# A change to a kernel

A Trainium2 kernel in raw Bass. Each change is traced through the code before it is run; then its result is given, and at the end why.

## The inputs

From the reference program:

~~~python
D_MODEL = 1024
BATCH = 1
SEQ = 512
DEPTH = 1
HEAD_DIM = 64
D_MIX = D_MODEL
RG_WIDTH = 3 * D_MIX // 8
HG_WIDTH = 3 * D_MIX // 8
SC_WIDTH = D_MIX - RG_WIDTH - HG_WIDTH
RG_HEADS = RG_WIDTH // HEAD_DIM
HG_HEADS = HG_WIDTH // HEAD_DIM
RG_CONV = 4
SC_CONV = 3
FFN_CONV = 3
RG_C = 8.0
HG_CHUNK = 64
D_FF = 2816
PLE_DIM = 256
EPS = 1e-6
PROJ_SIZES = [RG_WIDTH, RG_WIDTH,
              HG_WIDTH, HG_WIDTH, HG_WIDTH, HG_WIDTH,
              SC_WIDTH, SC_WIDTH, SC_WIDTH]
N_PROJ = sum(PROJ_SIZES)
PROJ_SPLITS = [int(s) for s in np.cumsum(PROJ_SIZES)[:-1]]
CHUNK = 64
Q_BLOCK = 128
NORM_EPS = 1e-6
MLA_HEADS = 8
MLA_Q_RANK = 384
MLA_KV_RANK = 256
MLA_NOPE = 64
MLA_ROPE = 32
MLA_QK_DIM = MLA_NOPE + MLA_ROPE
MLA_V = 64
ROPE_THETA = 10000.0
FOX_HEADS = 8
FOX_HEAD_DIM = 64
FOX_WIDTH = FOX_HEADS * FOX_HEAD_DIM
SSM_HEADS = 16
SSM_HEAD_DIM = 64
SSM_INNER = SSM_HEADS * SSM_HEAD_DIM
SSM_GROUPS = 2
SSM_STATE = 128
SSM_CONV = 4
N_BRANCH = 3
def setup_inputs(seed=0):
    out = dict(first_inputs(seed))
    for name, value in second_inputs(seed + 1).items():
        if name != "x":
            out[name + "_2"] = value
    return out
def setup_inputs(seed=0):
    import zlib
    import numpy as np
    out = dict(_drawn_inputs(seed))
    spreads = {}
    factors = {'rg_b_r': 8.0,
     'rg_b_i': 8.0,
     'mix_out_gain': 3.052,
     'norm_ffn_gain': 3.954,
     'norm_mix_g_2': 3.354,
     'b_gate_2': 8.0,
     'mla_q_norm_g_2': 8.0,
     'mla_kv_norm_g_2': 8.0,
     'mla_q_gain_2': 8.0,
     'mla_k_gain_2': 8.0,
     'fox_q_gain_2': 8.0,
     'fox_k_gain_2': 8.0,
     'ssm_conv_b_2': 22.966,
     'ssm_D_2': 200.0,
     'ssm_norm_g_2': 18.958,
     'norm_ffn_g_2': 12.221,
     'ffn_conv_b_2': 23.913}
    for name, (base, spread) in spreads.items():
        noise = np.random.default_rng([zlib.crc32(name.encode()), seed]).standard_normal(out[name].shape)
        drawn = base * np.exp(spread * noise) if base else spread * noise
        out[name] = __import__('jax').numpy.asarray(drawn.astype(out[name].dtype))
    for name, factor in factors.items():
        out[name] = (out[name] * factor).astype(out[name].dtype)
    return out
~~~

## The kernel

This version passes the check below. Parts that the changes do not touch are left out, as marked.

~~~python
from contextlib import ExitStack
import numpy as np
import concourse.bass as bass
from concourse import mybir
F32 = mybir.dt.float32
F32R = mybir.dt.float32r
I32 = mybir.dt.int32
ACT = mybir.ActivationFunctionType
ALU = mybir.AluOpType
AX = mybir.AxisListType.X
P = 128
S = 512
NT = S // P
D = 1024
KD = D // P
# ... lines 16 to 18 left out
HD = 64
RG, HG, SC = 3, 3, 2
A_U, A_GATE, B_Q, B_F, B_V, B_G, C_B, C_C, C_V = 0, 3, 6, 9, 12, 15, 18, 20, 22
N_PROJ = 24
EARLY = (0, 1, 2, 6, 7)
PLE = 256
MLA_Q, MLA_KV, ROPE = 384, 256, 32
NOPE, QK = 64, 96
# ... lines 27 to 59 left out
    for tile, name, rows, first in PARAM_ROWS:
# ... lines 61 to 64 left out
def pc(name, first=0):
    return PCOL[name, first]
# ... lines 67 to 81 left out
TILE0, CHUNK0, N_TILES = stage_bases()
# ... lines 83 to 86 left out
LEVELS = 7
def counted(names):
    return {n: i + 1 for i, n in enumerate(names.split())}
SMALL_W = 80
# ... lines 91 to 97 stand in the diff
TWO_PI_PARTS = [6.28125, 0.0019340515136718750, 1.255665914e-06]
PI_BELOW = 3.1415925
ROUNDING = 12582912.0
def inv_freq():
    inv = (1.0 / (np.float32(10000.0) ** (np.arange(0, ROPE, 2, dtype=np.float32) / np.float32(ROPE)))).astype(np.float32)
    return np.ascontiguousarray(np.concatenate([inv, inv])[:, None])
LOG_EXP = "natural_log_exp_and_others"
# ... lines 105 to 111 stand in the diff
STREAMED = ("ffn1", "final", "ffn2")
SQ_BASE = {name: sum(n for m, n in NORMS[:i] if m not in STREAMED) for i, (name, _) in enumerate(NORMS)}
NORM_BASE = {name: sum(n for _, n in NORMS[:i]) for i, (name, _) in enumerate(NORMS)}
X_IN, X_WOUT1, X_DOWN1, X_PLE, X_WOUT2, X_DOWN2 = 0, 8, 16, 24, 32, 40
RG_DVE = counted("u b2 recurrence gated")
RG_ACT = counted("r_sigmoid sigmoids exps beta gelus")
RG_PE = counted("r_gate i_gate")
# ... lines 119 to 121 left out
def build(nc, dram, out):
    ctx = ExitStack()
    with ctx:
        def sem(name):
            return ctx.enter_context(nc.semaphore(name))
# ... lines 127 to 130 left out
            t = nc.alloc_sbuf_tensor_at(name, shape, dt, offset=place["at"])
# ... lines 132 to 135 left out
        WHI = fixed("WHI", [P, 2, WT], F32R)
        WLO = fixed("WLO", [P, 2, WT], F32R)
# ... lines 138 to 140 left out
        ONES = fixed("ONES", [P, P])
# ... lines 142 to 144 left out
        CAUSAL = fixed("CAUSAL", [P, P])
# ... lines 146 to 148 left out
        PRM = fixed("PRM", [P, 5 * P])
        EPSC = fixed("EPSC", [P, 1])
# ... lines 151 to 161 left out
        def at(name, kb, shape, dt=F32):
            return nc.alloc_sbuf_tensor_at(name, shape, dt, offset=arena + int(kb * 1024))
# ... lines 164 to 166 left out
        Z = at("Z", 0, [P, N_PROJ, S])
# ... lines 168 to 220 left out
        YFHI = at("YFHI", 0, [P, 4, S], F32R)
        YFLO = at("YFLO", 8, [P, 4, S], F32R)
        YMHI = at("YMHI", 32, [P, 4, S], F32R)
        YMLO = at("YMLO", 40, [P, 4, S], F32R)
# ... lines 225 to 251 stand in the diff
        RS2 = nc.alloc_sbuf_tensor_at("RS2", [P, 2, S], F32, offset=r_at)
        YS2HI = at("YS2HI", 48, [P, KD, S], F32R)
        YS2LO = at("YS2LO", 64, [P, KD, S], F32R)
        MGHI = at("MGHI", 80, [P, KD, S], F32R)
# ... lines 256 to 260 left out
        fsum_d = nc.dram_tensor("fsum_d", (2, 8, S), F32).ap()
        yshi_d = nc.dram_tensor("yshi_d", (P, KD, S), F32R).ap()
        yslo_d = nc.dram_tensor("yslo_d", (P, KD, S), F32R).ap()
        x_acc, s_signs = sem("x_acc"), sem("s_signs")
        ss_dve, ss_act, ss_pe = sem("ss_dve"), sem("ss_act"), sem("ss_pe")
        s_rows, s_dec, s_spill, s_pos = sem("s_rows"), sem("s_dec"), sem("s_spill"), sem("s_pos")
        s_abc = [sem("s_abc0"), sem("s_abc1")]
# ... lines 268 to 273 stand in the diff
        mp_act, mp_dve, mp_pe = sem("mp_act"), sem("mp_dve"), sem("mp_pe")
        mh_p, mh_sq, mh_free, mh_ms, mh_r, mh_qk, mh_v, mh_va = (sem(f"mh_{x}") for x in "p sq free ms r qk v va".split())
        g_sig, g_mid, g_sum, g_hi, g_lo = (sem(f"g_{x}") for x in "sig mid sum hi lo".split())
        s_oa = sem("s_oa")
        s_reload, s_fcols = sem("s_reload"), sem("s_fcols")
        PS = ctx.enter_context(nc.psum_tensor("PS", [P, 8, S], F32))
        s_raw = [sem("s_raw0"), sem("s_raw1")]
        s_hi, s_lo, s_started = sem("s_hi"), sem("s_lo"), sem("s_started")
        s_chunk, s_bank_free = sem("s_chunk"), sem("s_bank_free")
        n_sq, n_ms, n_r, n_h, n_hi, n_lo = (sem(f"n_{x}") for x in "sq ms r h hi lo".split())
        s_x, n_sum = sem("s_x"), sem("n_sum")
        s_const, s_mask, s_zeroed, s_params, s_pt, s_ptc, s_setup_a, s_setup_v = (
            sem(x) for x in "s_const s_mask s_zeroed s_params s_pt s_ptc s_setup_a s_setup_v".split())
        s_xin, s_xt, s_small = sem("s_xin"), sem("s_xt"), sem("s_small")
        rg_dve, rg_act, rg_pe = sem("rg_dve"), sem("rg_act"), sem("rg_pe")
        sc_done = sem("sc_done")
        hg_act, hg_dve, hg_pe = sem("hg_act"), sem("hg_dve"), sem("hg_pe")
        hn_sq, hn_ps, hn_l, hn_r, hn_g, hn_y, hn_hi, hn_lo = (sem(f"hn_{x}") for x in "sq ps l r g y hi lo".split())
        f_acc, f_tap, f_silu, f_prod, f_hi, f_lo = (sem(f"f_{x}") for x in "acc tap silu prod hi lo".split())
        e_hi, e_lo, e_p, e_pt, e_phi, e_plo, e_pp, e_g = (
            sem(f"e_{x}") for x in "hi lo p pt phi plo pp g".split())
        s_ot, s_oc, s_out = sem("s_ot"), sem("s_oc"), sem("s_out")
        def f32(t):
            return t.bitcast(F32)
        def wtile(tensor, slot, kts, cols, offset=0):
# ... lines 299 to 303 left out
        def _(sp):
            def load(t, slot, kts, cols, src):
                if not isinstance(t, int) or t >= 2:
                    sp.wait_ge(s_lo, t - 1)
                half = kts // 2
# ... lines 309 to 386 left out
            with sp.Fori(0, 2) as i:
                for j in range(2):
                    t, slot = i * 2 + (t0 + j), (t0 + j) % 2
# ... lines 390 to 397 left out
            with sp.Fori(1, 3) as i:
                for pair in range(2):
                    col = sp.snap(i * 512 + (pair * 256 - 512))
                    for j, b in ((0, 0), (1, 1), (2, None), (3, 2), (4, None)):
                        n = t0 + 5 * pair + j
                        t, slot = i * 10 + (n - 10), n % 2
# ... lines 404 to 421 left out
        def _(pool):
# ... lines 423 to 451 left out
            def sum_squares(name, first):
                pool.wait_ge(n_h, NORM_BASE[name])
# ... lines 454 to 466 left out
            pool.dma_start(POSI[NOPE:QK, :], dram["positions_2"].broadcast_to([ROPE, S])).then_inc(s_pos, 16)
# ... lines 468 to 471 left out
            pool.dma_start(fsum_d[0], CUM[32:40, :]).then_inc(s_rows, 16)
            pool.dma_start(fsum_d[1], SMT[32:40, 4, :]).then_inc(s_rows, 16)
# ... lines 474 to 477 left out
            with pool.Fori(0, HEADS // 2) as i:
                for b in range(2):
                    pool.wait_ge(h_dfree, i * 2 + (b + 1))
                    pool.dma_start(ABC[:, b, :], acum_d[bass.ds(i * 2 + b, 1), :].broadcast_to([P, S])).then_inc(s_abc[b], 16)
# ... lines 482 to 509 stand in the diff
            pool.wait_ge(s_spill, 32)
            pool.dma_start(YS2HI[:], yshi_d).then_inc(s_reload, 16)
            pool.dma_start(YS2LO[:], yslo_d).then_inc(s_reload, 16)
            sum_squares("ffn2", X_WOUT2)
        @block.scalar
        def _(act):
            def hi_at(t):
                act.wait_ge(s_raw[t % 2], PER_LOAD * (t // 2 + 1))
                if t:
                    act.wait_ge(s_started, t)
                act.activation(WHI[:, t % 2, :], WRAW[:, t % 2, :], ACT.Copy).then_inc(s_hi, 1)
            def hi_in_loop(i, per, t):
                act.wait_ge(s_raw[t % 2], i * (per // 2 * PER_LOAD) + PER_LOAD * (t // 2 + 1))
                act.wait_ge(s_started, i * per + t)
                act.activation(WHI[:, t % 2, :], WRAW[:, t % 2, :], ACT.Copy).then_inc(s_hi, 1)
            def norm(name, src, ready, scratch, width, to=None):
                use, first, n = NORM_USE[name], NORM_BASE[name], NORM_N[name]
                if first:
                    act.wait_ge(n_h, first)
                    act.wait_ge(n_lo, LO_BEFORE[name])
                act.preload_act_table_set(LOG_EXP)
                for c in range(0 if name in STREAMED else n):
                    act.wait_ge(*ready(c))
                    act.activation(scratch[:, c, :], src(c), ACT.Square).then_inc(n_sq, 1)
                act.wait_ge(n_ms, use + 1)
                act.activation(LNT[:], PS[:, 4, :], ACT.Ln, bias=EPSC[:, 0:1], scale=1.0 / width)
                act.drain()
                act.activation(R[:], LNT[:], ACT.Exp, scale=-0.5).then_inc(n_r, 1)
                if to is not None:
                    for c in range(n):
                        act.wait_ge(n_h, first + c + 1)
                        act.activation(to[:, c, :], scratch[:, c, :], ACT.Copy).then_inc(n_hi, 1)
# ... lines 542 to 556 left out
            def ffn(n):
                t0, c0, tap, first = TILE0[f"up{n}"], CHUNK0[f"up{n}"], FFN_TAP[n][2], (n - 1) * NF
                act.preload_act_table_set(SILU)
                bias = pc("ffn_conv_b_2")
                with act.Fori(0, NF // 2) as i:
                    def newest(c, acc, chunk):
                        act.wait_ge(s_chunk, i * 4 + (c0 + c + 1))
                        act.activation(acc, PS[:, (c0 + c) % 4, :], ACT.Identity,
                                       bias=PRM[:, bass.ds(chunk + bias, 1)] if n == 2 else 0.0,
                                       scale=PRM[:, bass.ds(chunk + tap, 1)]).then_inc(f_acc, 1)
# ... lines 567 to 575 left out
                    for m in range(2):
                        act.wait_ge(f_prod, i * 2 + (first + m + 1))
                        act.activation(FHI[:, bass.ds(i * 2 + m, 1), :], FU[:, m:m + 1, :], ACT.Copy).then_inc(f_hi, 1)
# ... lines 579 to 590 left out
            act.activation(SOFT[:, 0, :], SOFT[:, 0, :], ACT.Exp, scale=-1.0).then_inc(s_setup_a, 1)
            act.wait_ge(n_lo, KD)
            evacuate("proj1", Z, part=(0, 2))
            evacuate("proj1", Z, part=(2, 3))
            act.wait_ge(s_setup_v, 1)
            act.activation(LOWB[:, 0, :], LOWB[:, 1, :], ACT.Exp).then_inc(s_setup_a, 1)
            act.wait_ge(rg_pe, RG_PE["r_gate"])
            for c in range(RG):
# ... lines 599 to 604 stand in the diff
                last = act.activation(IG[:, c, :], PS[:, 4 + c, :], ACT.Sigmoid,
                                      bias=PRM[:, pc("rg_b_i") + c:pc("rg_b_i") + c + 1])
            last.then_inc(rg_act, 1)
            act.drain()
            for c in range(RG):
                act.activation(TH[:, c, :], RR[:, c, :], ACT.Tanh, scale=CNEG[:, 0, c:c + 1])
                act.activation(AD[:, c, :], RR[:, c, :], ACT.Exp, scale=CNEG[:, 0, c:c + 1])
                last = act.activation(Z[:, A_U + c, :], RR[:, c, :], ACT.Exp, scale=CNEG[:, 1, c:c + 1])
            last.then_inc(rg_act, 1)
            evacuate("proj1", Z, part=(4, 5))
            act.wait_ge(rg_dve, RG_DVE["b2"])
# ... lines 616 to 622 stand in the diff
            act.preload_act_table_set(LOG_EXP)
            act.wait_ge(sc_done, 1)
            act.wait_ge(rg_dve, RG_DVE["gated"])
            for k, c in enumerate(EARLY):
                act.activation(Z[:, C_B + k, :], YP[:, c, :], ACT.Square).then_inc(hn_sq, 1)
            act.wait_ge(hn_ps, 1)
            act.activation(Z[:, C_B:C_B + 4, :], PS[:, 4:8, :], ACT.Ln, bias=EPSC[:, 0:1], scale=1.0 / HD)
            act.activation(Z[:, C_B + 4, :], PS[:, 0, :], ACT.Ln, bias=EPSC[:, 0:1], scale=1.0 / HD).then_inc(hn_l, 1)
            act.drain()
            act.activation(Z[:, C_B:C_B + 5, :], Z[:, C_B:C_B + 5, :], ACT.Exp, scale=-0.5).then_inc(hn_r, 1)
            with act.Fori(0, HG) as i:
# ... lines 634 to 637 left out
                act.activation(HVS[:], Z[:, bass.ds(i + B_V, 1), :], ACT.Copy).then_inc(hg_act, 1)
                dve("qk")
                act.activation(HG_[:], HG_[:], ACT.Ln).then_inc(hg_act, 1)
                for b in range(LEVELS):
                    dve(f"d{b}")
                    act.activation(HDD[:, b % 2, :], HDD[:, b % 2, :], ACT.Exp).then_inc(hg_act, 1)
# ... lines 644 to 646 left out
                act.activation(HEGL[:], HG_[:, P - 1:S:P], ACT.Exp).then_inc(hg_act, 1)
# ... lines 648 to 652 left out
                act.activation(YP[:, bass.ds(i + RG, 1), :], PS[:, 3:4, :], ACT.Copy).then_inc(hg_act, 1)
            act.drain()
            for c in range(RG, RG + HG):
                act.activation(SQ1[:, c, :], YP[:, c, :], ACT.Square).then_inc(hn_sq, 1)
            def hi_of(order):
                for k in order:
                    c = (EARLY + (3, 4, 5))[k]
                    act.wait_ge(hn_y, k + 1)
                    act.activation(HHI[:, c, :], YP[:, c, :], ACT.Copy).then_inc(hn_hi, 1)
# ... lines 662 to 665 left out
            act.activation(SQ1[:, RG:RG + HG, :], SQ1[:, RG:RG + HG, :], ACT.Exp, scale=-0.5).then_inc(hn_r, 1)
# ... lines 667 to 670 left out
            for c in range(KD):
                act.wait_ge(s_x, X_DOWN1 + c + 1)
                act.activation(HHI[:, c, :], X[:, c, :], ACT.Copy).then_inc(e_hi, 1)
            act.wait_ge(e_pt, 1)
            act.activation(PHI[:], PS[:, 6:8, :], ACT.Copy).then_inc(e_phi, 1)
            t0, c0 = TILE0["pleproj"], CHUNK0["pleproj"]
            hi_at(t0 + 1)
            for c in range(KD):
                act.wait_ge(s_chunk, c0 + c + 1)
                act.activation(PP[:, c, :], PS[:, (c0 + c) % 4, :], ACT.Copy).then_inc(s_bank_free, 1)
            act.drain().then_inc(e_pp, 1)
            t0, c0 = TILE0["plegate"], CHUNK0["plegate"]
            for c in range(KD):
                if c % 2 == 0:
                    hi_at(t0 + c // 2 + 1)
                act.wait_ge(s_chunk, c0 + c + 1)
                if c >= 2:
                    act.wait_ge(s_x, X_PLE + c - 1)
                act.activation(PG[:, c % 2, :], PS[:, (c0 + c) % 4, :], ACT.Sigmoid).then_inc(s_bank_free, 1)
                act.drain().then_inc(e_g, 1)
            norm("final", lambda c: X[:, c, :], lambda c: (s_x, X_PLE + c + 1), NRM, D)
            norm("mix2", lambda c: X[:, c, :], lambda c: (n_h, NORM_BASE["mix2"]), NRM, D, HHI)
            t, c = TILE0["small"], CHUNK0["small"]
# ... lines 694 to 699 stand in the diff
            act.activation(SMT[0:SMALL_W, 1, :], SMT[0:SMALL_W, 0, :], ACT.Abs)
            act.drain()
            act.activation(SMT[0:SMALL_W, 1, :], SMT[0:SMALL_W, 1, :], ACT.Exp, scale=-1.0)
            act.activation(SMB[64:80, 2:3], SMB[64:80, 2:3], ACT.Exp)
            act.drain().then_inc(ss_act, 1)
            t0, c0 = TILE0["xbc"], CHUNK0["xbc"]
            w, b = pc("ssm_conv_w_2") + 3 * NXBC, pc("ssm_conv_b_2")
            with act.Fori(0, 3) as i:
                for j in range(2):
                    hi_in_loop(i, 2, t0 + j + 1)
                    for m in range(2):
                        c = 2 * j + m
                        bank = (c0 + c) % 4
                        act.wait_ge(s_chunk, i * 4 + (c0 + c + 1))
                        act.activation(XBC[:, bass.ds(i * 4 + c, 1), :], PS[:, bank:bank + 1, :], ACT.Identity,
                                       bias=PRM[:, bass.ds(i * 4 + (b + c), 1)], scale=PRM[:, bass.ds(i * 4 + (w + c), 1)]
                                       ).then_inc(x_acc, 1)
            t0, c0 = TILE0["z"], CHUNK0["z"]
            for c in range(KD):
                if c % 2 == 0:
                    hi_at(t0 + c // 2 + 1)
                if c == 0:
                    act.wait_ge(s_bank_free, 4 + c0)
# ... lines 723 to 728 left out
                act.wait_ge(s_chunk, c0 + c + 1)
                act.activation(ZS[:, c, :], PS[:, (c0 + c) % 4, :], ACT.Silu).then_inc(s_bank_free, 1)
# ... lines 731 to 742 left out
            def attention(at):
                def out_of_bank(u):
                    nk = (u % 4 + 1) * P
                    act.wait_ge(a_t, at(u + 1))
                    if u >= 2:
                        act.wait_ge(a_pv, at(u - 1))
                    act.activation(PT[:, u % 2, 0:nk], PS[:, 4 + u % 2, 0:nk], ACT.Copy).then_inc(a_pt, 1)
                for u in range(8):
                    nk = (u % 4 + 1) * P
                    act.wait_ge(a_mx, at(u + 1))
                    if u >= 2:
                        act.wait_ge(a_t, at(u - 1))
                    act.activation(PR[:, u % 2, 0:nk], PS[:, u % 4, 0:nk], ACT.Exp, bias=NMX[:, 0, u:u + 1],
                                   accum_out=NMX[:, 1, u:u + 1]).then_inc(a_exp, 1)
                    if u:
                        out_of_bank(u - 1)
                out_of_bank(7)
                act.wait_ge(a_o, at(8))
            def heads_out(hi, first):
                for c in range(4):
                    act.wait_ge(o_t, first + c + 1)
                    act.activation(hi[:, c, :], PS[:, 4 + c, :], ACT.Copy).then_inc(o_hi, 1)
                act.wait_ge(o_lo, first + 4)
            t0, c0 = TILE0["foxqk"], CHUNK0["foxqk"]
            with act.Fori(0, 2) as i:
                def root(c):
                    act.wait_ge(q_ms, i * 4 + (c + 1))
                    act.wait_ge(q_done, i * 4 + (c + 1))
                    act.activation(RF[:, c % 2, :], PS[:, 4 + c % 2, :], ACT.Ln, bias=EPSC[:, 0:1], scale=1.0 / HD)
                    act.drain()
                    act.activation(RF[:, c % 2, :], RF[:, c % 2, :], ACT.Exp, scale=-0.5).then_inc(q_r, 1)
                for j in range(2):
                    hi_in_loop(i, 2, t0 + j + 1)
                    for m in range(2):
                        c = 2 * j + m
                        bank = (c0 + c) % 4
                        act.wait_ge(s_chunk, i * 4 + (c0 + c + 1))
                        if c >= 2:
                            act.wait_ge(q_ms, i * 4 + (c - 1))
                        act.activation(SQF[:, c % 2, :], PS[:, bank, :], ACT.Square).then_inc(q_sq, 1)
                        act.activation(QKR[:, bass.ds(i * 4 + c, 1), :], PS[:, bank:bank + 1, :], ACT.Copy
                                       ).then_inc(s_bank_free, 1)
# ... lines 785 to 790 stand in the diff
                for tc in range(NT):
                    c = c0 + 4 * half + tc
                    act.wait_ge(s_chunk, c + 1)
                    act.activation(VF[:, tc, half * 256:(half + 1) * 256], PS[:, c % 4, 0:256], ACT.Copy
# ... lines 795 to 821 stand in the diff
            with act.Fori(0, 2) as i:
                for j in range(2):
                    def head(k):
                        return i * 4 + (2 * j + k)
                    def root(hh):
                        act.wait_ge(mh_ms, head(hh + 3))
# ... lines 828 to 830 left out
                        act.activation(RS2[0:QK, :, :], RS2[0:QK, :, :], ACT.Exp, scale=-0.5).then_inc(mh_r, 1)
                    hi_in_loop(i, 2, t0 + j + 1)
                    for hh in range(2):
                        act.wait_ge(mh_p, head(hh + 1))
                        act.wait_ge(mh_ms, head(hh + 1))
                        act.activation(SQM[0:QK, 2 * hh, :], PS[0:QK, 2 * hh, :], ACT.Square)
                        act.activation(SQM[0:NOPE, 2 * hh + 1, :], PS[0:NOPE, 2 * hh + 1, :], ACT.Square).then_inc(mh_sq, 1)
                        act.wait_ge(mh_qk, head(hh + 1))
                        act.activation(QR[0:QK, hh, :], PS[0:QK, 2 * hh, :], ACT.Copy)
                        act.activation(KR[0:NOPE, hh, :], PS[0:NOPE, 2 * hh + 1, :], ACT.Copy).then_inc(mh_free, 1)
                    root(0)
                    act.wait_ge(mh_v, i * 2 + (j + 1))
                    act.activation(VA[:, :, bass.ds(i * 2 * P + j * P, P)], PS[:, 7, :].rearrange("p (q n) -> p q n", n=P),
                                   ACT.Copy).then_inc(mh_va, 1)
# ... lines 845 to 850 left out
            with act.Fori(0, 2) as i:
                for pair in range(2):
                    t, c, chunk = t0 + 5 * pair, c0 + 12 * pair, 2 * pair
                    act.wait_ge(g_lo, i * 4 + (chunk + 1))
                    def sigmoids(branch, to, first):
                        for m in range(2):
                            n = c + first + m
                            act.wait_ge(s_chunk, i * 24 + (n + 1))
                            act.activation(to[:, m, :], PS[:, n % 4, :], ACT.Sigmoid,
                                           bias=PRM[:, bass.ds(i * 4 + (gate + branch * KD + chunk + m), 1)]
# ... lines 861 to 882 left out
        def _(dve):
            def lo(t, slot):
                dve.wait_ge(s_hi, t + 1)
                dve.tensor_tensor(WLO[:, slot, :], WRAW[:, slot, :], f32(WHI[:, slot, :]), ALU.subtract
                                  ).then_inc(s_lo, 1)
            def add_lo(to, a, hi_part):
                return dve.tensor_tensor(to, a, f32(hi_part), ALU.subtract)
            def stt(out, in0, scalar, in1, op0=ALU.mult, op1=ALU.mult):
                return dve.scalar_tensor_tensor(out=out, in0=in0, scalar=scalar, in1=in1, op0=op0, op1=op1)
            def norm(name, src, gain, scratch, hi_to=None, lo_to=None, out=None):
                use, n = NORM_USE[name], NORM_N[name]
                dve.wait_ge(n_r, use + 1)
                def low(c):
                    dve.wait_ge(n_hi, LO_BEFORE[name] + c + 1)
                    add_lo(lo_to[:, c, :], scratch[:, c, :], hi_to[:, c, :]).then_inc(n_lo, 1)
                for c in range(n):
                    to = scratch[:, c, :] if out is None else out(c)
                    stt(to, src(c), PRM[:, gain + c:gain + c + 1], R[:]).then_inc(n_h, 1)
                    if lo_to is not None and c:
                        low(c - 1)
                if lo_to is not None:
                    low(n - 1)
# ... lines 905 to 1013 left out
            low = PRM[:, pc("hg_lower_bounds"):pc("hg_lower_bounds") + HG]
# ... lines 1015 to 1246 left out
                    def at(b):
                        return i * 2 + (8 * g + b + 1)
# ... lines 1249 to 1291 left out
            def attend(mask, at, col):
                for u in range(8):
                    scores(mask, u, at)
                    if u >= 3:
                        output(u - 3, at, col)
                for u in (5, 6, 7):
                    output(u, at, col)
            def heads_out(hi, lo_to, first):
                for c in range(4):
                    dve.wait_ge(o_hi, first + c + 1)
                    add_lo(lo_to[:, c, :], PS[:, 4 + c, :], hi[:, c, :]).then_inc(o_lo, 1)
            dve.tensor_scalar(QKG[:, 0:1], QKG[:, 0:1], HD ** -0.5, None, ALU.mult)
            dve.tensor_scalar(QKG[:, 2:3], QKG[:, 2:3], QK ** -0.5, None, ALU.mult)
            dve.drain().then_inc(q_done, 2)
            t0, c0 = TILE0["foxqk"], CHUNK0["foxqk"]
            with dve.Fori(0, 2) as i:
                def scaled(c):
                    qk = QKR[:, bass.ds(i * 4 + c, 1), :]
                    dve.wait_ge(q_r, i * 4 + (c + 1))
                    stt(qk, qk, QKG[:, bass.ds(i, 1)], RF[:, c % 2:c % 2 + 1, :])
                    dve.drain().then_inc(q_done, 1)
                for j in range(2):
                    lo(i * 2 + (t0 + j + 1), (t0 + j + 1) % 2)
                    for c in ((0,) if j == 0 else (1, 2)):
# ... lines 1316 to 1332 stand in the diff
                dve.tensor_scalar(SW[rope, n, half:ROPE], IDENT[rope, NOPE:NOPE + half], QKG[rope, 2 + n:3 + n], None, ALU.mult)
            dve.drain().then_inc(mp_dve, 1)
            ang, cos, n, t = (ANG[rope, k, :] for k in range(4))
            dve.wait_ge(s_pos, 16)
            dve.tensor_copy(ang, POSI[rope, :])
# ... lines 1338 to 1346 left out
            for part in TWO_PI_PARTS:
                stt(ang, n, -part, ang, op1=ALU.add)
                dve.drain()
            dve.tensor_scalar(t, ang, np.pi / 2, -TWO_PI, ALU.is_gt, ALU.mult)
            dve.drain()
            stt(cos, t, np.pi / 2, ang, ALU.add, ALU.add)
            dve.drain()
# ... lines 1354 to 1359 stand in the diff
            dve.wait_ge(mp_pe, MP_PE["kswap"])
            stt(KROT[rope, :], KROT[rope, :], QKG[rope, 3:4], cos)
            dve.tensor_tensor(MR[rope, :], PS[rope, 6, :], SIN[rope, :], ALU.mult)
# ... lines 1363 to 1368 stand in the diff
                for j in range(2):
                    lo(i * 2 + (t0 + j + 1), (t0 + j + 1) % 2)
                    for hh in range(2):
                        n = i * 4 + (2 * j + hh)
                        to_q, to_k = (lambda rows_, t=t: t[rows_, bass.ds(n, 1), :] for t in (QA, KA))
# ... lines 1374 to 1388 left out
            with dve.Fori(0, 2) as i:
                for pair in range(2):
                    t, c, chunk = t0 + 5 * pair, c0 + 12 * pair, 2 * pair
                    def gated(gate, to, first):
                        for m in range(2):
                            n = c + first + m
                            dve.wait_ge(g_sig, i * 12 + (6 * pair + gate + m + 1))
                            dve.wait_ge(s_chunk, i * 24 + (n + 1))
                            dve.tensor_tensor(to[:, m, :], to[:, m, :], PS[:, n % 4, :], ALU.mult).then_inc(s_bank_free, 1)
# ... lines 1398 to 1419 left out
        def _(pe):
            def mm(out, lhsT, rhs, start=True, stop=True):
                return pe.matmul(out, lhsT, rhs, start=start, stop=stop)
# ... lines 1423 to 1432 left out
            def weights(slot, kts, cols, m, offset=0, width=P):
                hi, lo = (wtile(t, slot, kts, cols, offset) for t in (WHI, WLO))
# ... lines 1435 to 1464 left out
            def norm(name, scratch):
                use, first, n = NORM_USE[name], SQ_BASE[name], NORM_N[name]
                if use:
                    pe.wait_ge(n_r, use)
                if name in STREAMED:
                    pe.wait_ge(n_sum, STREAMED.index(name) + 1)
                    last = mm(PS[:, 4, :], ONES[:], R[:])
                else:
                    for c in range(n):
                        pe.wait_ge(n_sq, first + c + 1)
                        last = mm(PS[:, 4, :], ONES[:], scratch[:, c, :], start=c == 0, stop=c == n - 1)
                last.then_inc(n_ms, 1)
# ... lines 1477 to 1586 left out
            for g in range(2):
# ... lines 1588 to 1606 left out
                with pe.Fori(0, 4) as i:
                    for b in range(2):
                        pe.wait_ge(h_m, i * 2 + (8 * g + b + 1))
                        for q in range(NT):
                            head = bass.ds(i * P + b * HD, HD)
                            last = mm(PS[:, q, head], DM[:, b, q * P:(q + 1) * P], XD[:, q, head])
                        last.then_inc(h_y, 1)
                pe.wait_ge(ss_dve, SS_DVE[f"ysum{g}"])
                for q in range(NT):
                    for j in range(4):
# ... lines 1617 to 1623 stand in the diff
                        pe.wait_ge(a_exp, at(u - 3))
                    mm(PS[:, u % 4, 0:(qb + 1) * P], QS[0:k_rows, slot + hh, qb * P:(qb + 1) * P],
                       KS[0:k_rows, slot + hh, 0:(qb + 1) * P]).then_inc(a_s, 1)
                def weighted(u):
                    pe.wait_ge(a_pt, at(u + 1))
                    if u >= 2:
                        pe.wait_ge(a_o, at(u - 1))
                    for kb in range(u % 4 + 1):
                        last = mm(PS[:, 6 + u % 2, 0:HD], PT[:, u % 2, kb * P:(kb + 1) * P], values(kb, u // 4),
                                  start=kb == 0, stop=kb == u % 4)
                    last.then_inc(a_pv, 1)
                for u in range(4):
                    score(u)
                for u in range(8):
                    pe.wait_ge(a_exp, at(u + 1))
                    if u >= 2:
                        pe.wait_ge(a_pt, at(u - 1))
                    for kb in range(u % 4 + 1):
                        last = pe.transpose(PS[:, 4 + u % 2, kb * P:(kb + 1) * P], PR[:, u % 2, kb * P:(kb + 1) * P], IDENT[:])
                    last.then_inc(a_t, 1)
                    if u < 4:
                        score(u + 4)
                    if u:
                        weighted(u - 1)
                weighted(7)
                pe.wait_ge(a_o, at(8))
            def heads_out():
                for c in range(4):
                    for q in range(NT):
                        last = pe.transpose(PS[:, 4 + c, q * P:(q + 1) * P], OH[:, q, c * P:(c + 1) * P], IDENT[:])
                    last.then_inc(o_t, 1)
            t0, c0 = TILE0["foxqk"], CHUNK0["foxqk"]
            with pe.Fori(0, 2) as i:
                def sums(c):
                    pe.wait_ge(q_sq, i * 4 + (c + 1))
                    if c >= 2:
                        pe.wait_ge(q_r, i * 4 + (c - 1))
                    mm(PS[:, 4 + c % 2, :], BONES[:], SQF[:, c % 2, :]).then_inc(q_ms, 1)
                for j in range(2):
                    pe.wait_ge(s_lo, i * 2 + (t0 + j + 1))
                    for m in range(2):
                        c = 2 * j + m
                        pe.wait_ge(s_bank_free, i * 4 + (c0 + c + 1))
                        exact(PS[:, (c0 + c) % 4, :], *weights((t0 + j) % 2, KD, 256, m * P), *moving(HHI, HLO), KD,
                              opening=m == 0).then_inc(s_chunk, 1)
# ... lines 1669 to 1672 left out
            for half in range(2):
                t = t0 + half
                pe.wait_ge(s_lo, t + 1)
                w_hi, w_lo = weights(t % 2, KD, 256, 0, width=256)
                for tc in range(NT):
                    c, cols = c0 + 4 * half + tc, slice(tc * P, (tc + 1) * P)
# ... lines 1679 to 1695 stand in the diff
                    pe.wait_ge(s_lo, t + 1)
# ... lines 1697 to 1712 stand in the diff
                for j in range(2):
                    slot = (t0 + j) % 2
                    def head(k):
                        return i * 4 + (2 * j + k)
                    def sums(hh):
# ... lines 1718 to 1723 left out
                        mm(PS[rope, 6, :], SW[rope, 0, :], QR[rope, hh, :]).then_inc(mh_ms, 1)
# ... lines 1725 to 1735 left out
                    for tc in range(NT):
                        cols = slice(tc * P, (tc + 1) * P)
                        last = exact(PS[:, 7, cols].rearrange("p (h n) -> p h n", n=HD), lambda k: CQHI[:, 3 + k, cols],
                                     lambda k: CQLO[:, 3 + k, cols], lambda k: v_hi[:, k], lambda k: v_lo[:, k], 2)
                    last.then_inc(mh_v, 1)
                    sums(1)
            pe.wait_ge(mh_va, 5)
            pe.wait_ge(mh_r, 9)
            pe.wait_ge(mh_qk, 10)
# ... lines 1745 to 1751 stand in the diff
            pe.wait_ge(o_lo, 8)
            with pe.Fori(0, 2) as i:
                for pair in range(2):
                    t, c = t0 + 5 * pair, c0 + 12 * pair
                    plan = ((0, 0, KD, 0, (HHI, HLO)), (1, 2, KD, 0, (HHI, HLO)), (2, 4, 4, 0, (YMHI, YMLO)),
                            (2, 6, 4, 1024, (YFHI, YFLO)), (3, 8, KD, 0, (HHI, HLO)), (4, 10, KD, 0, (YS2HI, YS2LO)))
                    for j, first, kts, offset, rhs in plan:
# ... lines 1759 to 1762 left out
                        for m in range(2):
                            n = c + first + m
                            pe.wait_ge(s_bank_free, i * 24 + (n + 1))
                            exact(PS[:, n % 4, :], *weights((t + j) % 2, kts, 256, m * P, offset=offset), *moving(*rhs), kts,
                                  opening=m == 0 and offset == 0).then_inc(s_chunk, 1)
# ... lines 1768 to 1791 left out
~~~

## The check

Each version is built for the chip and then run in the instruction-level simulator with its race detector on. The run must end, and the outputs must be finite and agree with the reference within bounds. A version can fail by a data race, a semaphore race, a deadlock, NaN or inf, wrong values, a read of memory that it has not written, or a refusal by the build. The simulator fills memory that was never written with NaN and refuses most reads of bytes that still belong to an earlier tile.

## Change 1, to the kernel above

~~~diff
--- before.py
+++ after.py
@@ -91,7 +91,7 @@
 SS_DVE = counted("v dl packed tok xdw0 h0 yt0 ysum0 y0 xdw1 h1 yt1 ysum1 y1")
 SS_ACT = counted("raw e silu pexp dec bt0 bt1")
 SS_PE = counted("tok turned0 states0 yoff0 yturned0 turned1 states1 yoff1 yturned1")
-MP_ACT = counted("squares trig")
+MP_ACT = counted("trig")
 MP_DVE = counted("swaps angles krot")
 MP_PE = counted("kswap")
 TWO_PI = 2 * np.pi
@@ -105,7 +105,7 @@
 SILU = "silu_and_others"
 SIGMOID = "sigmoid_and_others"
 SMALL_LOADS = 16 * 16
-NORMS = [("mix1", 8), ("ffn1", 8), ("final", 8), ("mix2", 8), ("ssm", 8), ("mlaq", 3), ("mlakv", 2), ("ffn2", 8)]
+NORMS = [("mix1", 8), ("ffn1", 8), ("final", 8), ("mix2", 8), ("ssm", 8), ("ffn2", 8)]
 NORM_USE = {name: i for i, (name, _) in enumerate(NORMS)}
 NORM_N = dict(NORMS)
 LO_BEFORE = {name: sum(n for m, n in NORMS[:i] if m != "final") for i, (name, _) in enumerate(NORMS)}
@@ -225,27 +225,30 @@
         PR = at("PR", 16, [P, 2, S])
         PT = at("PT", 20, [P, 2, S])
         OH = at("OH", 24, [P, NT, S])
-        QS = at("QS", 76, [P, 4, S])
-        KS = at("KS", 84, [P, 4, S])
         NMX = at("NMX", 98.5, [P, 3, 8])
         QKR = at("QKR", 32, [P, 8, S])
         VF = at("VF", 48, [P, NT, S])
         SQF = at("SQF", 56, [P, 2, S])
         RF = at("RF", 60, [P, 2, S])
-        CQHI = at("CQHI", 16, [P, 5, S], F32R)
-        CQLO = at("CQLO", 26, [P, 5, S], F32R)
-        CR = at("CR", 36, [P, 5, S])
-        ANG = at("ANG", 56, [P, 4, S])
-        NC = at("NC", 84, [P, 3, S])
-        QA = at("QA", 36, [P, 8, S])
-        KA = at("KA", 52, [P, 8, S])
-        VA = at("VA", 68, [P, NT, S])
-        SQM = at("SQM", 76, [P, 4, S])
-        QR = at("QR", 84, [P, 2, S])
-        KR = at("KR", 88, [P, 2, S])
+        FQS = at("FQS", 56, [P, 4, S])
+        FKS = at("FKS", 64, [P, 4, S])
+        CR = at("CR", 16, [P, 5, S])
+        NC = at("NC", 26, [P, 3, S])
+        CQHI = at("CQHI", 72, [P, 5, S], F32R)
+        CQLO = at("CQLO", 82, [P, 5, S], F32R)
+        ANG = at("ANG", 84, [P, 4, S])
+        QA = at("QA", 32, [P, 8, S])
+        KA = at("KA", 48, [P, 8, S])
+        VA = at("VA", 64, [P, NT, S])
+        SQM = at("SQM", 16, [P, 4, S])
+        QR = at("QR", 24, [P, 2, S])
+        KR = at("KR", 28, [P, 2, S])
+        MQS = at("MQS", 72, [P, 4, S])
+        MKS = at("MKS", 80, [P, 4, S])
         CG = at("CG", 92, [P, S])
         POSI = at("POSI", 94, [P, S], I32)
         SIN = at("SIN", 94, [P, S])
+        KSQ = SIN[0:ROPE, :]
         KROT = at("KROT", 96, [P, S])
         SW = at("SW", 98, [P, 2, ROPE])
         MR = nc.alloc_sbuf_tensor_at("MR", [P, S], F32, offset=reset_at)
@@ -268,6 +271,7 @@
         h_dfree, h_d, h_e, h_m, h_y = (sem(f"h_{x}") for x in "dfree d e m y".split())
         a_s, a_mx, a_exp, a_t, a_pt, a_pv, a_o = (sem(f"a_{x}") for x in "s mx exp t pt pv o".split())
         a_ready = sem("a_ready")
+        c_sq, c_ms, c_r, c_h, c_hi, c_lo = (sem(f"c_{x}") for x in "sq ms r h hi lo".split())
         s_frow = [sem("s_frow0"), sem("s_frow1")]
         q_sq, q_ms, q_r, q_done, v_out = (sem(x) for x in "q_sq q_ms q_r q_done v_out".split())
         o_t, o_hi, o_lo = sem("o_t"), sem("o_hi"), sem("o_lo")
@@ -482,28 +486,28 @@
             pool.wait_ge(n_lo, LO_BEFORE["ssm"] + KD)
             pool.dma_start(yshi_d, YSHI[:]).then_inc(s_spill, 16)
             pool.dma_start(yslo_d, YSLO[:]).then_inc(s_spill, 16)
-            pool.memset(QS[64:96, :, :], 1.0)
-            pool.memset(KS[64:96, :, :], 1.0)
+            pool.wait_ge(q_done, 10)
+            pool.memset(FQS[64:96, :, :], 1.0)
+            pool.memset(FKS[64:96, :, :], 1.0)
             pool.drain()
             with pool.Fori(0, 2) as i:
                 for j in range(2):
                     slots = slice(2 * j, 2 * j + 2)
                     pool.wait_ge(a_s, i * 16 + (8 * j + 8))
-                    pool.wait_ge(q_done, i * 2 + (j + 7))
-                    pool.dma_start(QS[65:66, slots, :], fsum_d[0:1, bass.ds(i * 4 + 2 * j, 2), :]).then_inc(s_frow[j], 16)
-                    pool.dma_start(KS[64:65, slots, :], fsum_d[1:2, bass.ds(i * 4 + 2 * j, 2), :]).then_inc(s_frow[j], 16)
+                    pool.dma_start(FQS[65:66, slots, :], fsum_d[0:1, bass.ds(i * 4 + 2 * j, 2), :]).then_inc(s_frow[j], 16)
+                    pool.dma_start(FKS[64:65, slots, :], fsum_d[1:2, bass.ds(i * 4 + 2 * j, 2), :]).then_inc(s_frow[j], 16)
                     for hh in range(2):
                         b = slice(hh * HD, (hh + 1) * HD)
-                        for to, first in ((QS, j), (KS, 4 + j)):
+                        for to, first in ((FQS, j), (FKS, 4 + j)):
                             pool.tensor_copy(to[0:HD, 2 * j + hh:2 * j + hh + 1, :], QKR[b, bass.ds(i * 2 + first, 1), :])
                     pool.drain().then_inc(a_ready, 1)
             pool.wait_ge(mh_qk, 10)
-            pool.wait_ge(mh_ms, 10)
+            pool.wait_ge(mh_v, 4)
             with pool.Fori(0, 2) as i:
                 for j in range(2):
                     pool.wait_ge(a_s, i * 16 + (8 * j + 40))
                     for hh in range(2):
-                        for to, of in ((QS, QA), (KS, KA)):
+                        for to, of in ((MQS, QA), (MKS, KA)):
                             pool.tensor_copy(to[0:QK, 2 * j + hh:2 * j + hh + 1, :], of[0:QK, bass.ds(i * 4 + (2 * j + hh), 1), :])
                     pool.drain().then_inc(a_ready, 1)
             pool.wait_ge(a_o, 64)
@@ -599,6 +603,7 @@
                 last = act.activation(RR[:, c, :], PS[:, 4 + c, :], ACT.Sigmoid,
                                       bias=PRM[:, pc("rg_b_r") + c:pc("rg_b_r") + c + 1])
             last.then_inc(rg_act, 1)
+            act.activation(Z[:, B_F:B_F + HG, :], Z[:, B_F:B_F + HG, :], ACT.Sigmoid)
             evacuate("proj1", Z, part=(3, 4))
             act.wait_ge(rg_pe, RG_PE["i_gate"])
             for c in range(RG):
@@ -616,7 +621,6 @@
             act.activation(TH[:], TH[:], ACT.Sqrt, scale=-1.0).then_inc(rg_act, 1)
             act.activation(Z[:, A_GATE:A_GATE + RG, :], Z[:, A_GATE:A_GATE + RG, :], ACT.Gelu_apprx_tanh
                            ).then_inc(rg_act, 1)
-            act.activation(Z[:, B_F:B_F + HG, :], Z[:, B_F:B_F + HG, :], ACT.Sigmoid)
             act.activation(Z[:, B_Q:B_Q + HG, :], Z[:, B_Q:B_Q + HG, :], ACT.Silu)
             act.activation(Z[:, B_G:B_G + HG, :], Z[:, B_G:B_G + HG, :], ACT.Silu).then_inc(hn_g, 1)
             evacuate("proj1", Z, part=(5, 6))
@@ -694,6 +698,7 @@
             hi_at(t + 1)
             act.wait_ge(s_chunk, c + 1)
             act.activation(SMC[0:SMALL_W, :], PS[0:SMALL_W, c % 4, :], ACT.Copy)
+            act.activation(KSQ, PS[0:ROPE, c % 4, :], ACT.Square)
             act.activation(KROT[NOPE:QK, :], PS[0:ROPE, c % 4, :], ACT.Copy).then_inc(s_bank_free, 1)
             act.drain().then_inc(ss_act, 1)
             act.wait_ge(ss_dve, SS_DVE["v"])
@@ -785,6 +790,11 @@
                         if c:
                             root(c - 1)
                 root(3)
+            act.wait_ge(mp_dve, MP_DVE["angles"])
+            act.activation(SIN[NOPE:QK, :], ANG[NOPE:QK, 0, :], ACT.Sin)
+            act.activation(ANG[NOPE:QK, 1, :], ANG[NOPE:QK, 1, :], ACT.Sin)
+            act.drain().then_inc(mp_act, 1)
+            act.preload_act_table_set(LOG_EXP)
             t0, c0 = TILE0["foxv"], CHUNK0["foxv"]
             for half in range(2):
                 hi_at(t0 + half + 1)
@@ -795,27 +805,30 @@
                                    ).then_inc(s_bank_free, 1)
             act.drain().then_inc(v_out, 1)
             act.wait_ge(s_spill, 32)
-            with act.Fori(0, 4) as i:
-                attention(lambda k: i * 8 + k)
-            heads_out(YFHI, 0)
             t0, c0 = TILE0["mlac"], CHUNK0["mlac"]
             for c in range(5):
                 if c % 2 == 0:
                     hi_at(t0 + c // 2 + 1)
                 act.wait_ge(s_chunk, c0 + c + 1)
+                if c >= 3:
+                    act.wait_ge(c_ms, c - 2)
+                act.activation(NC[:, c % 3, :], PS[:, (c0 + c) % 4, :], ACT.Square).then_inc(c_sq, 1)
                 act.activation(CR[:, c, :], PS[:, (c0 + c) % 4, :], ACT.Copy).then_inc(s_bank_free, 1)
+            act.wait_ge(c_ms, 5)
+            act.wait_ge(n_h, NORM_BASE["ffn2"])
+            act.activation(RS2[:, 0, :], PS[:, 4, :], ACT.Ln, bias=EPSC[:, 0:1], scale=1.0 / MLA_Q)
+            act.activation(RS2[:, 1, :], PS[:, 5, :], ACT.Ln, bias=EPSC[:, 0:1], scale=1.0 / MLA_KV)
             act.drain()
-            norm("mlaq", lambda c: CR[:, c, :], lambda c: (s_chunk, c0 + 5), NC, MLA_Q, CQHI)
-            norm("mlakv", lambda c: CR[:, 3 + c, :], lambda c: (s_chunk, c0 + 5), NC, MLA_KV, CQHI[:, 3:5, :])
-            act.wait_ge(n_lo, LO_BEFORE["ffn2"])
+            act.activation(RS2[:], RS2[:], ACT.Exp, scale=-0.5).then_inc(c_r, 1)
+            for c in range(5):
+                act.wait_ge(c_h, c + 1)
+                act.activation(CQHI[:, c, :], CR[:, c, :], ACT.Copy).then_inc(c_hi, 1)
+            act.wait_ge(c_lo, 5)
+            with act.Fori(0, 4) as i:
+                attention(lambda k: i * 8 + k)
+            heads_out(YFHI, 0)
             for hh in range(2):
-                act.activation(SQM[NOPE:QK, 2 * hh + 1, :], KROT[NOPE:QK, :], ACT.Square)
-            act.drain().then_inc(mp_act, 1)
-            act.wait_ge(mp_dve, MP_DVE["angles"])
-            act.activation(SIN[NOPE:QK, :], ANG[NOPE:QK, 0, :], ACT.Sin)
-            act.activation(ANG[NOPE:QK, 1, :], ANG[NOPE:QK, 1, :], ACT.Sin)
-            act.drain().then_inc(mp_act, 1)
-            act.preload_act_table_set(LOG_EXP)
+                act.activation(SQM[NOPE:QK, 2 * hh + 1, :], KSQ, ACT.Copy)
             for credit, n in ((mh_free, 2), (mh_va, 1), (mh_r, 1)):
                 act.drain().then_inc(credit, n)
             t0 = TILE0["mlahead"]
@@ -1316,17 +1329,7 @@
                         scaled(c)
                 scaled(3)
             t0 = TILE0["foxv"]
-            for t in (t0 + 1, t0 + 2):
-                lo(t, t % 2)
-            dve.wait_ge(s_spill, 32)
-            with dve.Fori(0, 4) as i:
-                attend(CAUSAL, lambda k: i * 8 + k, lambda hh: i * P + hh * HD)
-            heads_out(YFHI, YFLO, 0)
-            t0 = TILE0["mlac"]
-            for t in (t0 + 1, t0 + 2, t0 + 3):
-                lo(t, t % 2)
-            norm("mlaq", lambda c: CR[:, c, :], pc("mla_q_norm_g_2"), NC, CQHI, CQLO)
-            norm("mlakv", lambda c: CR[:, 3 + c, :], pc("mla_kv_norm_g_2"), NC, CQHI[:, 3:5, :], CQLO[:, 3:5, :])
+            lo(t0 + 1, (t0 + 1) % 2)
             half, rope = ROPE // 2, slice(NOPE, QK)
             for n in range(2):
                 dve.tensor_scalar(SW[rope, n, 0:half], IDENT[rope, NOPE + half:QK], -1.0, QKG[rope, 2 + n:3 + n], ALU.mult, ALU.mult)
@@ -1354,6 +1357,7 @@
             for v in (ang, cos):
                 dve.tensor_scalar(v, v, PI_BELOW, -PI_BELOW, ALU.min, ALU.max)
             dve.drain().then_inc(mp_dve, 1)
+            lo(t0 + 2, (t0 + 2) % 2)
             dve.tensor_scalar(CG[0:NOPE, :], ONES[0:NOPE, 0:1].broadcast_to([NOPE, S]), QKG[0:NOPE, 2:3], None, ALU.mult)
             dve.wait_ge(mp_act, MP_ACT["trig"])
             dve.tensor_scalar(CG[rope, :], cos, QKG[rope, 2:3], None, ALU.mult)
@@ -1363,6 +1367,22 @@
             dve.drain()
             dve.tensor_tensor(KROT[rope, :], KROT[rope, :], MR[rope, :], ALU.add)
             dve.drain().then_inc(mp_dve, 1)
+            t0 = TILE0["mlac"]
+            for t in (t0 + 1, t0 + 2, t0 + 3):
+                lo(t, t % 2)
+            dve.wait_ge(c_r, 1)
+            def low(c):
+                dve.wait_ge(c_hi, c + 1)
+                add_lo(CQLO[:, c, :], CR[:, c, :], CQHI[:, c, :]).then_inc(c_lo, 1)
+            for c in range(5):
+                g = pc("mla_q_norm_g_2") + c if c < 3 else pc("mla_kv_norm_g_2") + c - 3
+                stt(CR[:, c, :], CR[:, c, :], PRM[:, g:g + 1], RS2[:, c // 3, :]).then_inc(c_h, 1)
+                if c:
+                    low(c - 1)
+            low(4)
+            with dve.Fori(0, 4) as i:
+                attend(CAUSAL, lambda k: i * 8 + k, lambda hh: i * P + hh * HD)
+            heads_out(YFHI, YFLO, 0)
             dve.drain().then_inc(mh_qk, 2)
             t0 = TILE0["mlahead"]
             with dve.Fori(0, 2) as i:
@@ -1617,7 +1637,7 @@
                         last = pe.transpose(PS[:, 4 + j, q * P:(q + 1) * P], YT[:, q, j * P:(j + 1) * P], IDENT[:])
                 last.then_inc(ss_pe, 1)
             norm("ssm", NS)
-            def attention(k_rows, slot, at, values):
+            def attention(QS, KS, k_rows, slot, at, values):
                 def score(u):
                     hh, qb = u // 4, u % 4
                     if u >= 4:
@@ -1679,17 +1699,13 @@
                     pe.wait_ge(s_bank_free, c + 1)
                     exact(PS[:, c % 4, 0:256], lambda k: HHI[:, k, cols], lambda k: HLO[:, k, cols], w_hi, w_lo, KD,
                           opening=tc == 0).then_inc(s_chunk, 1)
-            pe.wait_ge(s_bank_free, 4 + CHUNK0["mlac"])
-            pe.wait_ge(v_out, 1)
-            pe.drain().then_inc(a_s, 16)
-            with pe.Fori(0, 2) as i:
-                for j in range(2):
-                    pe.wait_ge(a_ready, i * 2 + (j + 1))
-                    pe.wait_ge(s_frow[j], i * 32 + 32)
-                    attention(HD + 2, 2 * j, lambda k: i * 16 + (8 * j + k),
-                              lambda kb, hh: VF[:, kb, bass.ds(i * 2 * P + j * P + hh * HD, HD)])
-            heads_out()
+            pe.wait_ge(mp_dve, MP_DVE["swaps"])
+            mm(PS[NOPE:QK, 6, :], SW[NOPE:QK, 1, :], KROT[NOPE:QK, :]).then_inc(mp_pe, 1)
+            pe.wait_ge(q_r, 8)
             t0, c0 = TILE0["mlac"], CHUNK0["mlac"]
+            def latent_sums(c):
+                pe.wait_ge(c_sq, c + 1)
+                mm(PS[:, 4 + c // 3, :], ONES[:], NC[:, c % 3, :], start=c in (0, 3), stop=c in (2, 4)).then_inc(c_ms, 1)
             for c in range(5):
                 t, cols = t0 + c // 2, 256 if c < 4 else 128
                 if c % 2 == 0:
@@ -1697,16 +1713,24 @@
                 pe.wait_ge(s_bank_free, c0 + c + 1)
                 exact(PS[:, (c0 + c) % 4, :], *weights(t % 2, KD, cols, (c % 2) * P), *moving(HHI, HLO), KD,
                       opening=c % 2 == 0).then_inc(s_chunk, 1)
+                if c:
+                    latent_sums(c - 1)
+            latent_sums(4)
+            pe.wait_ge(s_bank_free, 4 + CHUNK0["merge"])
+            pe.wait_ge(v_out, 1)
+            pe.wait_ge(c_r, 1)
+            pe.wait_ge(mp_dve, MP_DVE["krot"])
+            pe.drain().then_inc(a_s, 16)
+            with pe.Fori(0, 2) as i:
+                for j in range(2):
+                    pe.wait_ge(a_ready, i * 2 + (j + 1))
+                    pe.wait_ge(s_frow[j], i * 32 + 32)
+                    attention(FQS, FKS, HD + 2, 2 * j, lambda k: i * 16 + (8 * j + k),
+                              lambda kb, hh: VF[:, kb, bass.ds(i * 2 * P + j * P + hh * HD, HD)])
+            heads_out()
+            rope = slice(NOPE, QK)
             pe.wait_ge(o_lo, 4)
-            norm("mlaq", NC)
-            norm("mlakv", NC)
-            rope = slice(NOPE, QK)
-            pe.wait_ge(mp_dve, MP_DVE["swaps"])
-            mm(PS[rope, 6, :], SW[rope, 1, :], KROT[rope, :]).then_inc(mp_pe, 1)
-            pe.wait_ge(mp_dve, MP_DVE["krot"])
-            pe.wait_ge(mp_act, MP_ACT["trig"])
-            pe.wait_ge(n_lo, LO_BEFORE["ffn2"])
-            pe.wait_ge(s_bank_free, 4 + CHUNK0["merge"])
+            pe.wait_ge(c_lo, 5)
             pe.drain().then_inc(mh_ms, 2)
             t0 = TILE0["mlahead"]
             with pe.Fori(0, 2) as i:
@@ -1745,7 +1769,7 @@
             with pe.Fori(0, 2) as i:
                 for j in range(2):
                     pe.wait_ge(a_ready, i * 2 + (j + 5))
-                    attention(QK, 2 * j, lambda k: i * 16 + (8 * j + k + 32),
+                    attention(MQS, MKS, QK, 2 * j, lambda k: i * 16 + (8 * j + k + 32),
                               lambda kb, hh: VA[:, kb, bass.ds(i * 2 * P + j * P + hh * HD, HD)])
             heads_out()
             t0, c0 = TILE0["merge"], CHUNK0["merge"]
~~~

### Trace

**Step 1. Hunks in order.**
- Counters: MP_ACT becomes one event (trig=1). MP_DVE stays swaps=1, angles=2, krot=3.
- NORMS drops mlaq and mlakv, so the ffn2 base changes.
- Arena: FQS 56–64, FKS 64–72, CR 16–26, NC 26–32, CQHI 72–82, CQLO 82–92, ANG 84–92, QA 32–48, KA 48–64, VA 64–72, SQM 16–24, QR 24–28, KR 28–32, MQS 72–80, MKS 80–88 (KiB). KSQ is SIN rows 0–31.
- New semaphores c_sq, c_ms, c_r, c_h, c_hi, c_lo.
- Pool: memsets wait `q_done` 10; fox and MLA copies get their own buffers; `mh_ms` 10 becomes `mh_v` 4.
- ACT: the B_F sigmoid moves earlier; KSQ is written in the small stage; the Sin pair moves ahead of foxv; mlac and its norm move ahead of fox attention.
- DVE: after foxqk, one `lo`, then SW, angles, the second `lo`, krot, mlac los, latent norm, fox attention.
- PE: QS/KS become arguments; kswap follows foxv, then mlac with sums in banks 4 and 5, then fox attention.

**Step 2. Norm counts.** NORM_BASE["ffn2"] is 5·8 = 40 and LO_BEFORE["ffn2"] is 32 (final is excluded). Removing both latent norms from all engines keeps NORM_USE contiguous, with ffn2 at 5. SQ_BASE counts mix1, mix2 and ssm, 24. These agree.

**Step 3. Fox operand buffers.** FQS covers SQF and RF. Does the memset overtake their readers? `dve.drain().then_inc(q_done, 2)` plus eight drains in `scaled` make 10, and the last follows the last RF read. PE read SQF before `q_ms`, which precedes `q_r` and `scaled`. Closed by `pool.wait_ge(q_done, 10)`.

**Step 4. B_F sigmoid.** It now stands after `evacuate("proj1", Z, part=(2, 3))` and before part (3,4). Which part holds chunks 9–11 is in a left-out definition, and so are the DVE readers of B_F. Nothing printed decides this place.

**Step 5. Latent sums.** NC slots are c%3. At c=3 ACT waits `c_ms` 1, which PE gives in `latent_sums(0)` after chunk 1. At c=4 it waits 2. Bank 4 takes c=0,1,2 and bank 5 takes 3,4, each with one start. PE's `q_r` 8 puts the fox root reads of banks 4 and 5 first. ACT waits `c_ms` 5 before its Ln reads. Sound in itself.

**Step 6. Weight handoff around foxv, ACT side.** In foxqk, `hi_in_loop(i, 2, t0 + j + 1)` runs for i=0,1 and j=0,1. With foxqk starting at tile T, it converts T+1, T+2, T+3, T+4. Foxqk has 8 chunks at two per tile, four tiles T..T+3, so foxv starts at V=T+4. After the loop tile V is converted. Each conversion increments `s_hi` once and `lo(t)` expects `t + 1`, so `s_hi` = V+1.

After `root(3)`, ACT now executes:
`act.wait_ge(mp_dve, MP_DVE["angles"])`, that is `mp_dve` ≥ 2.
Only after the two Sin activations does it reach `for half in range(2): hi_at(t0 + half + 1)`, whose first trip converts tile V+1 and raises `s_hi` to V+2.

**Step 7. The same place, DVE side.** The foxqk loop runs `lo(i * 2 + (t0 + j + 1), ...)`, also up to tile V. After `scaled(3)` comes:
`t0 = TILE0["foxv"]`
`lo(t0 + 1, (t0 + 1) % 2)`.
`lo` begins with `dve.wait_ge(s_hi, t + 1)`, here `s_hi` ≥ V+2. The SW writes, the drain that makes `mp_dve` 1 and the angle drain that makes it 2 all stand below this call in DVE's program.

**Step 8. Can another increment free either engine?** `s_hi` is incremented in `hi_at` and `hi_in_loop`, both ACT code, and the next such instruction is behind ACT's wait on `mp_dve`. `mp_dve` is incremented by DVE drains: swaps, angles and krot, all behind DVE's `lo`. Could ACT have converted V+1 inside foxqk? The last trip, i=1, j=1, gives 2 + T + 2 = T+4 = V, so no. The hunk shows `root(3)` directly followed by the new wait, with no conversion between. The printed DVE hunk is equally contiguous.

A check against the former code: DVE ran `lo` for V+1 and V+2, and ACT's first action after the loop was `hi_at(V+1)`. Those counts match, so the tile numbering is right. DVE did the angles after its los, which ACT's then-later trig wait permitted.

The cycle is: DVE waits for ACT's conversion of V+1; ACT waits for DVE's angles, which follow that wait. No timing breaks it.

**Step 9. What the other engines do.** PE can process foxv tile V, since `s_lo` reaches V+1. Its second half waits `s_lo` V+2, which comes from the blocked `lo(V+1)`. ACT also does not evacuate foxv chunks, so `s_bank_free` stops. Pool passes `q_done` 10, does its memsets, then waits `a_s` 8, which PE gives only after mlac. Everything stops.

**Step 10. Later places, briefly.** ANG 84–92 overlaps CQLO 82–92. DVE writes CQLO after krot in its own order, and `cos` is last read before the krot drain. CQHI, 72–82, is clear of ANG. OH 24–32 overlaps CR and NC; DVE writes OH only after `low(4)` and after the `c_r` wait, which follows the PE sums. PE waits `c_r` 1 and krot before attention takes banks 4–7. MQS and MKS cover CQHI/CQLO; Pool waits `mh_v` 4, after the last printed value matmuls. No earlier fault appears here, and none of it is reached.

**Step 11. Weighing.** The wait cycle at the foxqk to foxv boundary is certain on every schedule. The B_F move rests on unseen lines and would be the only earlier risk. The forecast is that ACT stands at `mp_dve` ≥ 2 and DVE at `s_hi` ≥ V+2 for ever.

Verdict before the run: it deadlocks (chance of passing: 3 in 100).

### Result

The version failed with a data race.

~~~text
RaceCondition: Single-core race (core 0)
READ(Z_76) without proper synchronization with prior op WRITE(Z_76) which is Activation instruction #36, but this READ is only synchronized with Activation instructions through #34.
Prior Instruction I-1392 : ACT Activation wait:S[s_chunk]>=10 out=[dt.float32@Z_76_set+4608:[[12288, 128], [1, 512]]] in=[dt.float32@PS_set+512:[[4096, 128], [1, 512]], 0, 1, 0] func=ActivationFunctionType.Copy  update:S[s_bank_free]++1
Current Instruction I-1408 : ACT Activation out=[dt.float32@Z_76_set+4608:[[12288, 128], [1, 1536]]] in=[dt.float32@Z_76_set+4608:[[12288, 128], [1, 1536]], 0, 1, 0] func=ActivationFunctionType.Sigmoid 
~~~

## Trying a fix

The reader I-1408 is the moved Sigmoid: B_F is 9, so 9·512 = 4608 and its 1536 elements are chunks 9 to 11. The writer I-1392 is the Copy of chunk 9, which waits `s_chunk` ≥ 10, likely in `evacuate` part (2, 3). Both are on ACT, and queue order does not make a read after a write safe. ACT is known finished only through #34; the write is #36. Moving the Sigmoid up took it from behind the `act.drain()` after the i_gate sigmoids. An `act.drain()` directly before it supplies the completion and keeps the move. Steps 6 to 8 hold too: DVE's `lo(t0 + 1, ...)` needs ACT's conversion of V+1, which stands behind `MP_DVE["angles"]`. That conversion has to precede the wait, once only.

~~~diff
--- before.py
+++ after.py
@@ -604,4 +604,5 @@
                                       bias=PRM[:, pc("rg_b_r") + c:pc("rg_b_r") + c + 1])
             last.then_inc(rg_act, 1)
+            act.drain()
             act.activation(Z[:, B_F:B_F + HG, :], Z[:, B_F:B_F + HG, :], ACT.Sigmoid)
             evacuate("proj1", Z, part=(3, 4))
@@ -791,4 +792,5 @@
                             root(c - 1)
                 root(3)
+            hi_at(TILE0["foxv"] + 1)
             act.wait_ge(mp_dve, MP_DVE["angles"])
             act.activation(SIN[NOPE:QK, :], ANG[NOPE:QK, 0, :], ACT.Sin)
@@ -798,5 +800,6 @@
             t0, c0 = TILE0["foxv"], CHUNK0["foxv"]
             for half in range(2):
-                hi_at(t0 + half + 1)
+                if half:
+                    hi_at(t0 + half + 1)
                 for tc in range(NT):
                     c = c0 + 4 * half + tc
~~~

The drain finishes the copies of chunks 9 to 11 before the Sigmoid reads them. The hoisted `hi_at` needs only the load and PE's start of tile V, which needs nothing behind the angles; DVE then passes its `lo` and gives the angles. V+1 and V+2 are still converted once each, in order, so the `s_hi` counts stay. The remaining risk is a race in the new arena layout, where earlier tenants are partly left out. Chance of passing: 72 in 100.

The patched version passed the check.

The run confirms that both edits together pass the check; the patched version was not run on a chip. The drain cures the race by ordering completion. The hoisted conversion would break the wait cycle, but no run tested that hunk alone. That part (2, 3) holds chunk 9 was a guess at left-out lines, marked likely.

## Why change 1 failed

The rule comes from the message: queue order does not complete an earlier write for a later read on the same engine. `last.then_inc(rg_act, 1)` holds nothing back on ACT.

The Trainium skill's VectorE page calls such a read unsafe without a semaphore, yet reports stale reads gone after one intervening DVE op. Several ACT instructions intervene here, so harm on a chip is unclear.

The trace in hindsight. Step 4 went wrong. It asked only which part holds chunks 9–11 and who on DVE reads them, then said "Nothing printed decides this place." The neighbours on ACT were not examined. `N_PROJ = 24` and part bounds running up to `part=(5, 6)` suggest four chunks a part, so part (2, 3) would be 8–11, which fits the message.

Step 11 rightly called the move the only earlier risk, yet set it aside as resting on unseen lines and forecast the deadlock. The run stopped at the race on the sigmoid, which stands far earlier in ACT's program.

The cycle of steps 6 to 8 recounts correctly, but no run shows it. The patched version lacks it: `hi_at(TILE0["foxv"] + 1)` now precedes the `mp_dve` wait, and `if half:` keeps that conversion from running twice.

To carry over. When an instruction is moved earlier on its engine, find which instructions, those of the same engine included, wrote what it reads, and check that a drain or a wait covering each such write still stands between them.
